# A change to a kernel

A Trainium2 kernel in raw Bass. Each change is traced through the code before it is run; then its result is given, and at the end why.

## The inputs

From the reference program:

~~~python
D_MODEL = 1024
BATCH = 1
SEQ = 256
DEPTH = 2
GRID_W = 64
CTX_LEN = 256
N_MIXERS = 4
GROUP_W = D_MODEL // N_MIXERS
MIX_W = N_MIXERS * GROUP_W
HEAD_DIM = 64
N_FOURIER = GROUP_W // HEAD_DIM
N_DIFF = GROUP_W // HEAD_DIM
DIFF_QK = HEAD_DIM // 2
DIFF_V = HEAD_DIM
N_NA = GROUP_W // HEAD_DIM
NA_KH_MAX = 8
NA_KW = 16
N_GMLP = GROUP_W // HEAD_DIM
CHUNK = 128
D_FF = 2816
CONV_W = 3
ROPE_BASE = 10000.0
Q_BLOCK = 128
EPS = 1e-6
IN_W = GROUP_W + 3 * GROUP_W + 3 * GROUP_W + 2 * GROUP_W
N_MIXERS_2 = 3
D_FF_2 = 4 * D_MODEL
NORM_EPS = 1e-6
DN_K_HEADS = 8
DN_V_HEADS = 16
DN_HEAD_K = 128
DN_HEAD_V = 128
DN_GROUP = DN_V_HEADS // DN_K_HEADS
DN_K_DIM = DN_K_HEADS * DN_HEAD_K
DN_V_DIM = DN_V_HEADS * DN_HEAD_V
DN_QKV_DIM = 2 * DN_K_DIM + DN_V_DIM
DN_IN_DIM = DN_QKV_DIM + DN_V_DIM + 4 * DN_V_HEADS
SHORT_CONV = 5
DN_CHUNK = 64
GLA_HEADS = 4
GLA_K_DIM = D_MODEL // 2
GLA_V_DIM = D_MODEL
GLA_HEAD_K = GLA_K_DIM // GLA_HEADS
GLA_HEAD_V = GLA_V_DIM // GLA_HEADS
def setup_inputs(seed=0):
    out = dict(first_inputs(seed))
    for name, value in second_inputs(seed + 1).items():
        if name != "x":
            out[name + "_2"] = value
    return out
def setup_inputs(seed=0):
    import zlib
    import numpy as np
    out = dict(_drawn_inputs(seed))
    spreads = {}
    factors = {'g_mix': 8.0,
     'g_ffn': 5.98,
     'diff_qn': 8.0,
     'diff_kn': 8.0,
     'diff_subln': 38.549,
     'na_qn': 8.0,
     'na_kn': 8.0,
     'na_rpb': 64.0,
     'gmlp_norm': 8.0,
     'gmlp_b': 8.0,
     'ffn_conv_b': 6.5,
     'norm_mix_g_2': 6.658,
     'norm_ffn_g_2': 17.456,
     'dn_norm_g_2': 26.63,
     'gla_gate_b2_2': 6.503,
     'gla_norm_g_2': 48.032}
    for name, (base, spread) in spreads.items():
        noise = np.random.default_rng([zlib.crc32(name.encode()), seed]).standard_normal(out[name].shape)
        drawn = base * np.exp(spread * noise) if base else spread * noise
        out[name] = jnp.asarray(drawn.astype(out[name].dtype))
    for name, factor in factors.items():
        out[name] = (out[name] * factor).astype(out[name].dtype)
    return out
~~~

## The kernel

This version passes the check below. Parts that the changes do not touch are left out, as marked.

~~~python
import math
from contextlib import ExitStack
import numpy as np
import concourse.bass as bass
from concourse import mybir
F32 = mybir.dt.float32
ALU = mybir.AluOpType
ACT = mybir.ActivationFunctionType
AX = mybir.AxisListType
D = 1024
KT = D // 128
SEQ = 256
TOK = 2 * SEQ
DEPTH = 2
GRID_W = 64
EPS = 1e-6
RING = 4
CHUNK_COLS = 256
CHUNK = KT * CHUNK_COLS
D_FF = 2816
FT = D_FF // 128
PAIRS = FT // 2
D_FF2 = 4096
FT2 = D_FF2 // 128
# ... lines 25 to 32 left out
    at, out = 0, {}
# ... lines 34 to 45 left out
VEC = _offsets(VEC_SIZES)
C1_SIZES = [("blk32", 128), ("blk64", 128), ("rope", 128), ("cos", 256), ("sin", 256), ("dft_n", 1024),
            ("dft_c", 128), ("dft_s", 128), ("namask", 64)]
C1 = _offsets(C1_SIZES)
# ... lines 50 to 62 stand in the diff
    ctx = ExitStack()
    with ctx:
        def sb(name, cols):
            return ctx.enter_context(nc.sbuf_tensor(name, [128, cols], F32))
# ... lines 67 to 69 left out
        x_sb = sb("x_sb", KT * TOK)
        h_sb = sb("h_sb", KT * TOK)
        arena = sb("arena", 28672)
        vec = sb("vec", VEC["end"])
# ... lines 74 to 90 stand in the diff
        def v(name, n=1, at=0):
            return vec[:, VEC[name] + at:VEC[name] + at + n]
# ... lines 93 to 98 left out
        def spread(ap, n, axis):
            ap = ap.unsqueeze(axis)
            shape = list(ap.shape)
            shape[axis] = n
            return ap.to_broadcast(shape)
        P = area(0, 18 * 512, s=18)
# ... lines 105 to 116 left out
        act1 = area(0, FT * 512, k=FT)
        Z = area(FT * 512, 2048, q=4)
# ... lines 119 to 125 stand in the diff
                    scores_ready max_ready exp_done weights_ready wt_psum wt_ready o_ready o_copied
                    sub_sq sub_sum sub_rinv y_ready
                    z_init conv_done sig_tanh act_ready x_done""")
        slot_sem = [S[f"slot{i}"] for i in range(RING)]
        n_chunks = t["stream"].shape[0]
        at = {"chunk": 0, "result": 0}
        sched = {}
        def plan(name, chunks, results):
            sched[name] = (at["chunk"], at["result"])
            at["chunk"] += chunks
# ... lines 136 to 144 stand in the diff
        if BLOCKS == 2:
            plan_second(plan)
# ... lines 147 to 149 left out
        second = SecondBlock(B) if BLOCKS == 2 else None
# ... lines 151 to 203 stand in the diff
                    rho = 2 * c + half
                    if rho >= 4:
                        pe.wait_ge(S["bank_free"], r0 + rho - 3)
                    slot = (n0 + c) % RING
                    if c in TOKEN_MAJOR:
# ... lines 209 to 214 stand in the diff
                    else:
# ... lines 216 to 222 stand in the diff
                for g in range(groups):
                    arrived(pe, n)
                    for half in range(2):
                        rho = 2 * cp + half
                        if g == 0 and rho >= 4:
                            pe.wait_ge(S["bank_free"], r0 + rho - 3)
                        k_products(pe, bank(rho % 4)[:, 0:tok],
# ... lines 230 to 237 stand in the diff
                dve.wait_ge(S["products"], 2 * (n0 + cp * groups + groups - 1) + half + 1)
# ... lines 239 to 247 stand in the diff
                g = u0 + u
                if u >= 2:
                    pe.wait_ge(S["exp_done"], g - 1)
                keys = P[:, (4 if kind == "diff" else 10) + hd // 2, st * SEQ:TOK]
                queries = P[:, (2 if kind == "diff" else 8) + hd // 2, st * SEQ + qt * 128:st * SEQ + qt * 128 + 128]
                width, count = (32, 2) if kind == "diff" else (64, 1)
                for c in range(count):
                    p = (hd % 2) * 64 + c * 32
                    ins = pe.matmul(bank(2 * (u % 2) + c)[:, 0:TOK - st * SEQ], queries[p:p + width], keys[p:p + width],
                                    start=True, stop=True)
                ins.then_inc(S["scores_ready"], 1)
# ... lines 259 to 269 left out
            def values(u):
# ... lines 271 to 275 left out
                nk = 4 - 2 * st
                vs = 6 if kind == "diff" else 12
# ... lines 278 to 325 stand in the diff
                g = u0 + u
# ... lines 327 to 336 left out
            def copy_wt(u):
# ... lines 338 to 342 left out
                nk = 4 - 2 * st
                act.copy(WT[:, u % 2, 0:nk, :], bank(4 + u % 2)[:, 0:nk * 128].rearrange("p (k q) -> p k q", k=nk))\
                   .then_inc(S["wt_ready"], 1)
            n = len(units)
# ... lines 347 to 356 stand in the diff
                kind, st, hd, qt = units[u]
# ... lines 358 to 413 left out
        def pe_mixers1(pe, li):
# ... lines 415 to 455 left out
            for i in range(2):
# ... lines 457 to 462 stand in the diff
            return act.activation(dst, dst, ACT.Exp, scale=-0.5)
        def act_mixers1(act, li):
            n0, r0 = sched[f"1in{li}"]
# ... lines 466 to 575 left out
            dve.drain().then_inc(S["y_ready"], 1)
# ... lines 577 to 583 stand in the diff
                    rho = 2 * c + half
                    free = r0 + rho - 3
# ... lines 586 to 599 stand in the diff
            with act.Fori(0, PAIRS) as j:
                for q in range(4):
                    act.wait_ge(S["products"], 4 * j + (2 * n0 + q + 1))
                    if q == 0:
                        act.wait_ge(S["act_ready"], j + (PAIRS * li + 1))
                    col = VEC[f"conv{li}"] + 4 * q
# ... lines 606 to 610 left out
        def dve_ffn1(dve, li):
            streams = 2 if li < DEPTH - 1 else 1
            tok = streams * SEQ
            with dve.Fori(0, PAIRS) as j:
# ... lines 615 to 628 left out
                dve.tensor_scalar(e, e, 0.5, 0.5, ALU.mult, ALU.add)
# ... lines 630 to 666 stand in the diff
        def _(sp):
            for n in range(RING):
                sp.dma_start(ring[:, n * CHUNK:(n + 1) * CHUNK], t["stream"][n]).then_inc(slot_sem[n], 16)
# ... lines 670 to 682 left out
        def _(act):
# ... lines 684 to 689 left out
            def load_nab(li):
                rpb = t["rpb"]
                for hd in range(4):
                    for qt in range(2):
                        for r in range(2):
                            row = 7 - (2 * qt + r)
                            off = ((li * 4 + hd) * GRID_W * RPB_H + row) * RPB_W + 15
                            src = bass.AP(tensor=rpb.tensor, offset=off,
# ... lines 698 to 701 left out
            act.activation(silu_c[:, :], v("c", 4 * KT), ACT.Tanh, scale=0.5).then_inc(S["silu_tanh"], 1)
# ... lines 703 to 715 stand in the diff
        @block.vector
        def _(dve):
            dve.memset(eps, EPS)
# ... lines 719 to 734 stand in the diff
# ... lines 735 to 737 left out
        def _(pe):
            pe.wait_ge(S["loaded_vec"], 48)
# ... lines 740 to 751 stand in the diff
        @block.gpsimd
        def _(pool):
# ... lines 754 to 757 left out
QKV_CHUNKS = 16
Z_CHUNKS = 8
DN_HEADS = 16
UP2_CHUNKS = D_FF2 // CHUNK_COLS
# ... lines 762 to 764 left out
ORDER = ((2, 3, 0, 1), (3, 2, 1, 0))
LAST = (DELTA_C - 1, 0)
def plan_second(plan):
    plan("2qkv", QKV_CHUNKS, 2 * QKV_CHUNKS)
    plan("2z", Z_CHUNKS, 2 * Z_CHUNKS)
    plan("2out0", OUT_CHUNKS * 2, KT)
    plan("2up0", UP2_CHUNKS, 2 * UP2_CHUNKS)
# ... lines 772 to 778 stand in the diff
    plan("2down1", OUT_CHUNKS * 4, KT)
# ... lines 780 to 786 stand in the diff
# ... lines 787 to 796 left out
        area = self.b["area"]
# ... lines 798 to 808 left out
# ... lines 809 to 815 stand in the diff
            for c in range(RING):
                b["arrived"](pe, n0 + c, i)
                for half in range(2):
                    rho = 2 * c + half
# ... lines 820 to 826 stand in the diff
            for i in range(4):
                ins = pe.matmul(self.b["bank"](4 + i), self.b["ones"][:, :], self.buf[i], start=True, stop=True)
# ... lines 829 to 834 left out
    def dve_norms(self, dve, inst, batches, src, scalar):
        for g in range(batches):
            part = src[:, 2048 * g:2048 * (g + 1)]
            dve.drain()
            dve.tensor_tensor(self.b["area"](24576, 2048), part, part, ALU.mult).then_inc(self.S2["l_sq"], 1)
            dve.wait_ge(self.S2["l_rinv"], inst + g + 1)
            dve.scalar_tensor_tensor(part, part, scalar(g), self.b["area"](26624, 2048), ALU.mult, ALU.mult)
        dve.drain()
# ... lines 843 to 850 stand in the diff
# ... lines 851 to 876 left out
        b, T, bank, ident = self.b, self.S2, self.b["bank"], self.b["ident"]
# ... lines 878 to 936 left out
    def act_delta(self, act):
        b, S, T = self.b, self.b["S"], self.S2
        bank = b["bank"]
        n0, r0 = b["sched"]["2qkv"]
# ... lines 941 to 959 left out
        act.activation(self.t1, self.t1, ACT.Ln, bias=1.0)
# ... lines 961 to 970 left out
        with act.Fori(0, 4) as i:
            for c in range(4):
                for d in range(2):
                    S_, M, AT, QE, KTL, D_, DT, Y = self.buf[8 * d:8 * d + 8]
# ... lines 975 to 978 left out
                for d in range(2):
                    DT = self.buf[8 * d + 6]
                    act.wait_ge(T[f"dt_psum{d}"], 4 * i + (c + 1))
                    act.copy(DT, bank(4 * d)).then_inc(T[f"dt_ready{d}"], 1)
                for d in range(2):
                    Y = self.buf[8 * d + 7]
# ... lines 985 to 991 stand in the diff
                act.wait_ge(S["products"], 4 * j + (2 * n0 + q + 1))
                if q == 0:
                    act.wait_ge(T["z_ready"], j + 1)
                act.activation(Z[:, q, :], bank(q), ACT.Tanh, scale=0.5).then_inc(T["z_tanh"], 1)
    def pool_delta(self, pool):
# ... lines 997 to 999 left out
        with pool.Fori(0, 4) as i:
# ... lines 1001 to 1006 left out
            for c in range(4):
                for d in range(2):
                    S_, M, AT, QE, KTL, D_, DT, Y = self.buf[8 * d:8 * d + 8]
# ... lines 1010 to 1020 left out
                    pool.tensor_tensor(at, at, self.b["spread"](self.tri(d), 4, 1), ALU.mult)
# ... lines 1022 to 1024 left out
                        pool.tensor_tensor(qe, qe, self.b["spread"](q, 2, 1), ALU.mult)
                    pool.drain().then_inc(T[f"masked{d}"], 1)
    def dve_delta(self, dve):
        b, S, T = self.b, self.b["S"], self.S2
        bank, spread, small, vec = b["bank"], b["spread"], b["small"], b["vec"]
# ... lines 1030 to 1053 left out
        rows = self.gates[:, 640:704]
# ... lines 1055 to 1072 left out
        with dve.Fori(0, 4) as i:
# ... lines 1074 to 1080 stand in the diff
            for q in range(4):
# ... lines 1082 to 1091 left out
        bank, spread, small = b["bank"], b["spread"], b["small"]
# ... lines 1093 to 1126 left out
            dve.scalar_tensor_tensor(heads(D_), heads(D_), -1.0, spread(b["ident"][:, :], 4, 1), ALU.mult, ALU.add)\
# ... lines 1128 to 1165 left out
        area, h_sb = self.b["area"], self.b["h_sb"]
# ... lines 1167 to 1169 left out
        self.go = area(8192, 2048, m=8)
# ... lines 1171 to 1181 left out
    def pe_gla(self, pe):
        b, S, T = self.b, self.b["S"], self.S2
# ... lines 1184 to 1190 stand in the diff
            for half in range(2):
                rho = 2 * c + half
                if r0 + rho >= 4:
                    pe.wait_ge(S["bank_free"], r0 + rho - 3)
                if 4 <= c < 8:
# ... lines 1196 to 1200 left out
                    ins.then_inc(S["products"], 1)
# ... lines 1202 to 1208 stand in the diff
# ... lines 1209 to 1268 left out
        for hd in range(4):
            for vt in range(2):
                ins = pe.matmul(bank(4, 2)[:, hd * 256:(hd + 1) * 256], b["ones"][:, :], sq[:, hd, vt, :],
# ... lines 1272 to 1278 stand in the diff
        self.gla_views()
        n0, r0 = b["sched"]["2gla"]
        for rho in range(2 * GLA_CHUNKS):
# ... lines 1282 to 1300 left out
        act.activation(L, L, ACT.Ln, bias=1.0).then_inc(T["lg_ln"], 1)
# ... lines 1302 to 1337 left out
    def dve_gla(self, dve):
        b, S, T = self.b, self.b["S"], self.S2
        bank, spread, small = b["bank"], b["spread"], b["small"]
        self.gla_views()
        n0, r0 = b["sched"]["2gla"]
# ... lines 1343 to 1360 left out
        dve.scalar_tensor_tensor(b["area"](10240, 4096), b["area"](10240, 4096), 0.0, b["area"](21504, 4096),
                                 ALU.min, ALU.subtract)
# ... lines 1363 to 1403 left out
                        dve.tensor_tensor(heads(AT), scores, spread(b["ident"][:, :], 4, 1), ALU.mult)\
# ... lines 1405 to 1430 left out
        go = b["area"](8192, 2048)
        dve.tensor_tensor(b["area"](21504, 2048), go, go, ALU.mult).then_inc(T["or_sq"], 1)
# ... lines 1433 to 1436 left out
                                     b["area"](23552, 1024, h=4), ALU.mult, ALU.mult)
# ... lines 1438 to 1450 stand in the diff
        with act.Fori(0, UP2_CHUNKS // 2) as j:
            for q in range(4):
# ... lines 1453 to 1466 stand in the diff
        b["pe_norm"](pe, 4)
        self.pe_delta(pe)
# ... lines 1469 to 1487 stand in the diff
        self.views()
        act.wait_ge(T["arena_free"], 1)
        act.dma_start(b["x"][:, :, SEQ:TOK], t["ctx2"].rearrange("p (k c) -> p k c", k=KT)).then_inc(T["loaded_c2"], 16)
        act.dma_start(self.c2[:, :], t["c2"]).then_inc(T["loaded_c2"], 16)
        act.dma_start(self.kst[:, 0:512], t["w_ab"]).then_inc(T["loaded_c2"], 16)
        act.dma_start(b["small"][:, 64:96], t["a_log"]).then_inc(T["loaded_c2"], 16)
# ... lines 1494 to 1513 stand in the diff
        self.pool_delta(pool)
        if LAYERS2 == 2:
            self.pool_gla(pool)
    def dve(self, dve):
# ... lines 1518 to 1536 stand in the diff
    j, i = np.indices((128, 128))
# ... lines 1538 to 1570 left out
def _chunks(wt):
    K, N = wt.shape
    groups = -(-K // D)
    if groups * D != K:
        full = np.zeros((groups * D, N), wt.dtype)
        full[:K] = wt
        wt = full
    a = wt.reshape(groups, KT, 128, N // CHUNK_COLS, CHUNK_COLS).transpose(3, 0, 2, 1, 4)
    return a.reshape(-1, 128, CHUNK)
# ... lines 1580 to 1591 left out
    tok = np.arange(SEQ)
# ... lines 1593 to 1601 left out
    norm = 1.0 / math.sqrt(SEQ * HEAD)
# ... lines 1603 to 1610 left out
def layout(i, BLOCKS=2):
# ... lines 1612 to 1619 stand in the diff
        stream.append(_chunks(up))
# ... lines 1621 to 1623 left out
    for li in range(DEPTH):
# ... lines 1625 to 1628 left out
        dq, dk, nq, nk = (rep(i[n][li]) for n in ("diff_qn", "diff_kn", "na_qn", "na_kn"))
        vecs += [_cols(i["b_ada"][li]), _cols(i["g_mix"][li]), _cols(i["g_ffn"][li]), conv,
                 dq, dq, dk, dk, nq, nq, nk, nk, rep(i["diff_subln"][li]), _cols(i["gmlp_norm"][li])]
    for li in range(DEPTH):
# ... lines 1633 to 1662 left out
~~~

## The check

Each version is built for the chip and then run in the instruction-level simulator with its race detector on. The run must end, and the outputs must be finite and agree with the reference within bounds. A version can fail by a data race, a semaphore race, a deadlock, NaN or inf, wrong values, a read of memory that it has not written, or a refusal by the build. The simulator fills memory that was never written with NaN and refuses most reads of bytes that still belong to an earlier tile.

## Change 1, to the kernel above

~~~diff
--- before.py
+++ after.py
@@ -50,13 +50,13 @@
 D1_SIZES = [("lam0", 128), ("lam1", 128), ("ws0", 512), ("ws1", 512), ("gb0", 256), ("gb1", 256)]
 D1 = _offsets(D1_SIZES)
 ADA_CHUNKS = 6 * D // CHUNK_COLS
-ADA_GROUPS = ADA_CHUNKS // 2
 IN1_CHUNKS = 9
 OUT_CHUNKS = D // CHUNK_COLS
 UP_CHUNKS = 2 * D_FF // CHUNK_COLS
 FT_GROUPS = -(-FT // KT)
-BLOCK1_CHUNKS = ADA_CHUNKS + IN1_CHUNKS + OUT_CHUNKS + UP_CHUNKS + OUT_CHUNKS * FT_GROUPS
-NEXT_ADA = ("1ada1", "2ada0")
+MIX_ADA = 2 * D // CHUNK_COLS
+ADA_PARTS = {"ada_first": (0, MIX_ADA), "ada_next0": (MIX_ADA, 2 * ADA_CHUNKS),
+             "ada_next1": (2 * ADA_CHUNKS, 3 * ADA_CHUNKS), "ada_last": (3 * ADA_CHUNKS, 4 * ADA_CHUNKS)}
 SLOT_ORDER = "fourier q k v q k v u v"
 TOKEN_MAJOR = (0, 3, 6, 8)
 def build_program(nc, t, out, BLOCKS=2):
@@ -74,17 +74,20 @@
         ones = sb("ones", 128)
         ident = sb("ident", 128)
         silu_c = sb("silu_c", 4 * KT)
-        mods = sb("mods", 96)
-        amul = sb("amul", 4 * KT)
+        silu_w = sb("silu_w", 2 * KT * 32)
+        rows = sb("rows", 512)
+        sel = sb("sel", 2)
+        mods = sb("mods", 4 * 96)
+        amul = sb("amul", 4 * 4 * KT)
         rinv = sb("rinv", TOK)
         small = sb("small", 128)
         psum = ctx.enter_context(nc.psum_tensor("psum", [128, 8 * 512], F32))
         w = ring[:, :].rearrange("p (r k c) -> p r k c", r=RING, k=KT)
         x = x_sb[:, :].rearrange("p (k t) -> p k t", k=KT)
         h = h_sb[:, :].rearrange("p (k t) -> p k t", k=KT)
-        silu = silu_c[:, :].rearrange("p (b k s) -> p b k s", b=2, k=KT)
-        mod = mods[:, :].rearrange("p (m s) -> p m s", s=2)
-        a_mul = amul[:, :].rearrange("p (n k s) -> p n k s", n=2, k=KT)
+        silu = silu_w[:, :].rearrange("p (b k s) -> p b k s", b=2, k=KT)
+        mod = mods[:, :].rearrange("p (l m s) -> p l m s", l=4, s=2)
+        a_mul = amul[:, :].rearrange("p (l n k s) -> p l n k s", l=4, n=2, k=KT)
         eps = small[:, 0:1]
         def bank(b, n=1):
             return psum[:, b * 512:(b + n) * 512]
@@ -119,7 +122,7 @@
         ZE = area(FT * 512 + 2048, 1024, q=2)
         assert FT * 512 + 3072 <= 20480
         S = sems("""slot0 slot1 slot2 slot3 products bank_free loaded_vec loaded_x loaded_c1 loaded_nab
-                    silu_tanh silu_ready ada_copied ada_turned next_copied next_turned mods_ready stored
+                    silu_tanh silu_ready ada_copied ada_turned mods_ready stored
                     n_sq n_sum n_rinv n_normed h_ready
                     g_in g_tanh g_done qk_sq qk_sum qk_rinv qk_normed rot_ready qk_ready lam_in lam_exp
                     f_cols f_copied f_rows gm_sq gm_rinv gm_ready gm_prod gm_done
@@ -136,9 +139,10 @@
             at["result"] += results
         for li in range(DEPTH):
             if li == 0:
-                plan("1ada0", ADA_CHUNKS, 0)
+                plan("ada_first", MIX_ADA, 0)
             plan(f"1in{li}", IN1_CHUNKS, 2 * IN1_CHUNKS)
-            plan(NEXT_ADA[li], ADA_CHUNKS, 0)
+            first, end = ADA_PARTS[f"ada_next{li}"]
+            plan(f"ada_next{li}", end - first, 0)
             plan(f"1out{li}", OUT_CHUNKS, KT)
             plan(f"1up{li}", UP_CHUNKS, 2 * UP_CHUNKS)
             plan(f"1down{li}", OUT_CHUNKS * FT_GROUPS, KT)
@@ -151,53 +155,65 @@
         def arrived(pe, n, extra=None):
             value = 16 * (n // RING + 1)
             pe.wait_ge(slot_sem[n % RING], value if extra is None else 16 * extra + value)
-        def k_products(pe, out_ap, lhs, rhs, nk=KT, first=True, last=True):
+        def k_products(pe, out_ap, lhs, rhs, nk=KT, first=True, last=True, ready=None):
             for k in range(nk):
+                if ready is not None:
+                    pe.wait_ge(S["h_ready"], ready + k + 1)
                 ins = pe.matmul(out_ap, lhs(k), rhs(k), start=first and k == 0, stop=last and k == nk - 1)
             ins.then_inc(S["products"], 1)
-        def pe_ada(pe, name, blk, inst):
-            n0, _ = sched[name]
-            if inst == 0:
+        def ada_at(name, i):
+            first, end = ADA_PARTS[name]
+            return sched[name][0] + i, first + i
+        def pe_ada(pe, name, i):
+            n, a = ada_at(name, i)
+            if a == 0:
                 pe.wait_ge(S["silu_ready"], 1)
-            def turn(g):
-                pe.wait_ge(S["ada_copied"], ADA_GROUPS * inst + g + 1)
-                rows = h_sb[0:2, 512 * (g % 2):512 * (g % 2) + 512]
-                for m in range(4):
-                    ins = pe.transpose(bank(6)[:, 2 * (4 * g + m):2 * (4 * g + m) + 2], rows[:, 128 * m:128 * (m + 1)],
-                                       ident[0:2, 0:2])
-                ins.then_inc(S["ada_turned"], 1)
-            for g in range(ADA_GROUPS):
-                if g >= 2:
-                    pe.wait_ge(S["ada_copied"], ADA_GROUPS * inst + g - 1)
-                for c in range(2):
-                    n = n0 + 2 * g + c
-                    arrived(pe, n)
-                    for half in range(2):
-                        for k in range(half * KT // 2, (half + 1) * KT // 2):
-                            ins = pe.matmul(bank(4 + g % 2)[0:2, c * 256:(c + 1) * 256], silu[:, blk, k, :],
-                                            w[:, n % RING, k, :], start=k == 0, stop=k == KT - 1)
-                        ins.then_inc(S["products"], 1)
-                if g >= 1:
-                    turn(g - 1)
-            turn(ADA_GROUPS - 1)
-        def act_ada(act, name, inst):
-            n0, _ = sched[name]
-            for g in range(ADA_GROUPS):
-                act.wait_ge(S["products"], 2 * n0 + 4 * (g + 1))
-                if g >= 2:
-                    act.wait_ge(S["ada_turned"], ADA_GROUPS * inst + g - 1)
-                act.copy(h_sb[0:2, 512 * (g % 2):512 * (g % 2) + 512], bank(4 + g % 2)[0:2, :])\
-                   .then_inc(S["ada_copied"], 1)
-        def pe_norm(pe, k):
-            pe.wait_ge(S["n_sq"], k + 1)
+            elif i > 0:
+                pe_turn(pe, a - 1)
+            arrived(pe, n)
+            for half in range(2):
+                for j in range(4):
+                    k = 4 * half + j
+                    ins = pe.matmul(bank(7)[32 * j:32 * (j + 1), 0:256], silu[:, a // (2 * ADA_CHUNKS), k, :],
+                                    w[:, n % RING, k, :], start=half == 0, stop=half == 1)
+                ins.then_inc(S["products"], 1)
+        def turned(l, m0=0, m1=48):
+            at = 256 + 96 * (l % 2)
+            return bank(7)[:, at + 2 * m0:at + 2 * m1]
+        def pe_turn(pe, a):
+            pe.wait_ge(S["ada_copied"], a + 1)
+            l, c = divmod(a, ADA_CHUNKS)
+            for m in range(2):
+                ins = pe.matmul(turned(l, 2 * c + m, 2 * c + m + 1), rows[:, 256 * (a % 2) + 128 * m:256 * (a % 2) + 128 * (m + 1)],
+                                sel[:, :], start=True, stop=True)
+            ins.then_inc(S["ada_turned"], 1)
+        def pe_ada_all(pe, name):
+            first, end = ADA_PARTS[name]
+            for i in range(end - first):
+                pe_ada(pe, name, i)
+            pe_turn(pe, end - 1)
+        def act_ada(act, name, i):
+            n, a = ada_at(name, i)
+            act.wait_ge(S["products"], 2 * (n + 1))
+            if a >= 2:
+                act.wait_ge(S["ada_turned"], a - 1)
+            act.copy(rows[:, 256 * (a % 2):256 * (a % 2) + 256], bank(7)[:, 0:256]).then_inc(S["ada_copied"], 1)
+        def act_ada_all(act, name):
+            first, end = ADA_PARTS[name]
+            for i in range(end - first):
+                act_ada(act, name, i)
+        def pe_norm_part(pe, k, kt, cols):
+            pe.wait_ge(S["n_sq"], KT * k + kt + 1)
+            ins = pe.matmul(bank(5)[:, 0:cols], ones[:, :], h[:, kt, 0:cols], start=kt == 0, stop=kt == KT - 1)
+            if kt == KT - 1:
+                ins.then_inc(S["n_sum"], 1)
+        def pe_norm(pe, k, cols=TOK):
             for kt in range(KT):
-                ins = pe.matmul(bank(5), ones[:, :], h[:, kt, :], start=kt == 0, stop=kt == KT - 1)
-            ins.then_inc(S["n_sum"], 1)
+                pe_norm_part(pe, k, kt, cols)
         def in1_tokens(li, c):
             return SEQ if li == DEPTH - 1 and c in (1, 4, 7) else TOK
         def pe_in1(pe, li):
             n0, r0 = sched[f"1in{li}"]
-            pe.wait_ge(S["h_ready"], KT * (2 * li + 1))
             for c in range(IN1_CHUNKS):
                 arrived(pe, n0 + c)
                 for half in range(2):
@@ -209,6 +225,8 @@
                         for tt in range(2):
                             tok = half * SEQ + tt * 128
                             for k in range(KT):
+                                if rho == 0 and tt == 0:
+                                    pe.wait_ge(S["h_ready"], KT * 2 * li + k + 1)
                                 ins = pe.matmul(bank(rho % 4)[:, tt * 256:(tt + 1) * 256], h[:, k, tok:tok + 128],
                                                 w[:, slot, k, :], start=k == 0, stop=k == KT - 1)
                         ins.then_inc(S["products"], 1)
@@ -216,7 +234,7 @@
                         tok = in1_tokens(li, c)
                         k_products(pe, bank(rho % 4)[:, 0:tok], lambda k: w[:, slot, k, half * 128:(half + 1) * 128],
                                    lambda k: h[:, k, 0:tok])
-        def pe_residual(pe, name, src, groups, kts, tok):
+        def pe_residual(pe, name, src, groups, kts, tok, norm=None):
             n0, r0 = sched[name]
             n = n0
             for cp in range(OUT_CHUNKS):
@@ -230,8 +248,12 @@
                                    lambda k: w[:, n % RING, k, half * 128:(half + 1) * 128],
                                    lambda k: src[:, g * KT + k, 0:tok],
                                    nk=min(KT, kts - g * KT), first=g == 0, last=g == groups - 1)
+                        if norm is not None and g == groups - 1 and rho >= 1:
+                            pe_norm_part(pe, norm, rho - 1, tok)
                     n += 1
-        def dve_residual(dve, name, groups, gate, streams):
+            if norm is not None:
+                pe_norm_part(pe, norm, KT - 1, tok)
+        def dve_residual(dve, name, groups, gate, streams, l, norm=False):
             n0, r0 = sched[name]
             for rho in range(KT):
                 cp, half = divmod(rho, 2)
@@ -239,9 +261,12 @@
                 for s in range(streams):
                     part = x[:, rho, s * SEQ:(s + 1) * SEQ]
                     ins = dve.scalar_tensor_tensor(part, bank(rho % 4)[:, s * SEQ:(s + 1) * SEQ],
-                                                   mod[:, gate * KT + rho, s:s + 1], part, ALU.mult, ALU.add)
+                                                   mod[:, l, gate * KT + rho, s:s + 1], part, ALU.mult, ALU.add)
                 ins.then_inc(S["bank_free"], 1)
-            dve.drain()
+                dve.drain()
+                if norm:
+                    part = x[:, rho, 0:streams * SEQ]
+                    dve.tensor_tensor(h[:, rho, 0:streams * SEQ], part, part, ALU.mult).then_inc(S["n_sq"], 1)
         def pe_attention(pe, li, units, u0):
             def scores(u):
                 kind, st, hd, qt = units[u]
@@ -278,48 +303,29 @@
                 p = (hd % 2) * 64
                 for k in range(nk):
                     kt = 2 * st + k
-                    ins = pe.matmul(bank(6)[p:p + 64, 0:128],
-                                    P[:, vs + kt // 2, (kt % 2) * 256 + hd * 64:(kt % 2) * 256 + hd * 64 + 64],
+                    ins = pe.matmul(bank(6)[:, 0:128],
+                                    P[:, vs + kt // 2, (kt % 2) * 256 + (hd // 2) * 128:(kt % 2) * 256 + (hd // 2) * 128 + 128],
                                     WT[:, u % 2, k, :], start=k == 0, stop=k == nk - 1)
                 ins.then_inc(S["o_ready"], 1)
             n = len(units)
+            ada = f"ada_next{li}"
+            scores(0)
             for u in range(n + 2):
-                if u < n:
-                    scores(u)
+                if u + 1 < n:
+                    scores(u + 1)
+                adas = next_ada_at(li, u, n)
+                for i in adas[:1]:
+                    pe_ada(pe, ada, i)
                 if 1 <= u <= n:
                     transposes(u - 1)
                 if u >= 2:
                     values(u - 2)
-                for idx in next_ada_at(u, n):
-                    pe_next_ada(pe, li, idx)
-            pe_next_ada(pe, li, ADA_CHUNKS)
-        def next_ada_at(u, units):
-            per = -(-ADA_CHUNKS // units)
-            return range(min(per * u, ADA_CHUNKS), min(per * (u + 1), ADA_CHUNKS))
-        def pe_next_ada(pe, li, idx):
-            n = sched[NEXT_ADA[li]][0] + idx
-            at = ADA_CHUNKS * li + idx
-            rows, turned = bank(7)[0:2, 0:256], bank(7)[:, 256:352]
-            if idx >= 1:
-                pe.wait_ge(S["next_copied"], at)
-                for m in range(2):
-                    col = 4 * (idx - 1) + 2 * m
-                    ins = pe.transpose(turned[:, col:col + 2],
-                                       h_sb[0:2, 256 * ((idx - 1) % 2) + 128 * m:256 * ((idx - 1) % 2) + 128 * (m + 1)],
-                                       ident[0:2, 0:2])
-                ins.then_inc(S["next_turned"], 1)
-            if idx < ADA_CHUNKS:
-                arrived(pe, n)
-                for half in range(2):
-                    for k in range(half * KT // 2, (half + 1) * KT // 2):
-                        ins = pe.matmul(rows, silu[:, li, k, :], w[:, n % RING, k, :], start=k == 0, stop=k == KT - 1)
-                    ins.then_inc(S["products"], 1)
-        def act_next_ada(act, li, idx):
-            n = sched[NEXT_ADA[li]][0] + idx
-            act.wait_ge(S["products"], 2 * (n + 1))
-            if idx >= 2:
-                act.wait_ge(S["next_turned"], ADA_CHUNKS * li + idx - 1)
-            act.copy(h_sb[0:2, 256 * (idx % 2):256 * (idx % 2) + 256], bank(7)[0:2, 0:256]).then_inc(S["next_copied"], 1)
+                for i in adas[1:]:
+                    pe_ada(pe, ada, i)
+            pe_turn(pe, ADA_PARTS[ada][1] - 1)
+        def next_ada_at(li, u, units):
+            first, end = ADA_PARTS[f"ada_next{li}"]
+            return list(range(min(u, units) * (end - first) // units, min(u + 1, units) * (end - first) // units))
         def act_attention(act, li, units, u0):
             def exponentials(u):
                 kind, st, hd, qt = units[u]
@@ -347,10 +353,13 @@
             for u in range(n + 1):
                 if u < n:
                     exponentials(u)
+                adas = next_ada_at(li, u, n)
+                for i in adas[:1]:
+                    act_ada(act, f"ada_next{li}", i)
                 if u >= 1:
                     copy_wt(u - 1)
-                for idx in next_ada_at(u, n):
-                    act_next_ada(act, li, idx)
+                for i in adas[1:]:
+                    act_ada(act, f"ada_next{li}", i)
         def dve_attention(dve, li, units, u0):
             neg_lam = small[:, 4:5]
             def maxima(u):
@@ -457,6 +466,8 @@
                 ins = pe.matmul(bank(4 + i), c1("blk64"), SCR[:, i * 512:(i + 1) * 512], start=True, stop=True)
             ins.then_inc(S["sub_sum"], 1)
             pe.wait_ge(S["y_ready"], li + 1)
+        def act_log_exp_set(act):
+            act.preload_act_table_set("natural_log_exp_and_others")
         def act_rsqrt(act, dst, src, scale):
             act.activation(dst, src, ACT.Ln, bias=eps, scale=scale)
             act.drain()
@@ -577,7 +588,6 @@
         def pe_ffn1(pe, li):
             tok = TOK if li < DEPTH - 1 else SEQ
             n0, r0 = sched[f"1up{li}"]
-            pe.wait_ge(S["h_ready"], KT * (2 * li + 2))
             def up(i, c):
                 arrived(pe, n0 + c, i)
                 for half in range(2):
@@ -586,14 +596,14 @@
                     pe.wait_ge(S["bank_free"], free if i is None else 2 * RING * i + free)
                     k_products(pe, bank(rho % 4)[:, 0:tok],
                                lambda k: w[:, (n0 + c) % RING, k, half * 128:(half + 1) * 128],
-                               lambda k: h[:, k, 0:tok])
+                               lambda k: h[:, k, 0:tok], ready=KT * (2 * li + 1) if rho == 0 else None)
             with pe.Fori(0, UP_CHUNKS // RING) as i:
                 for c in range(RING):
                     up(i, c)
             for c in range(UP_CHUNKS // RING * RING, UP_CHUNKS):
                 up(None, c)
             pe.wait_ge(S["act_ready"], PAIRS * (li + 1) + 1)
-            pe_residual(pe, f"1down{li}", act1, FT_GROUPS, FT, tok)
+            pe_residual(pe, f"1down{li}", act1, FT_GROUPS, FT, tok, 2 if li == 0 else None)
         def act_ffn1(act, li):
             tok = TOK if li < DEPTH - 1 else SEQ
             n0, r0 = sched[f"1up{li}"]
@@ -630,37 +640,39 @@
                 dve.drain()
                 dve.tensor_tensor(act1[:, bass.ds(2 * j, 2), 0:tok], e, Z[:, 2:4, 0:tok], ALU.mult)\
                    .then_inc(S["act_ready"], 1)
-            dve_residual(dve, f"1down{li}", FT_GROUPS, 5, streams)
-        def act_norm(act, k, part):
-            act.wait_ge(S["n_sum"], k + 1)
-            act_rsqrt(act, rinv[:, :], bank(5), 1.0 / D).then_inc(S["n_rinv"], 1)
+            dve_residual(dve, f"1down{li}", FT_GROUPS, 5, streams, li, li == 0)
+        def act_norm(act, use, l, part, norm=None, streams=2):
+            if norm is not None:
+                act_log_exp_set(act)
+                act.wait_ge(S["n_sum"], norm + 1)
+                act_rsqrt(act, rinv[:, 0:streams * SEQ], bank(5)[:, 0:streams * SEQ], 1.0 / D).then_inc(S["n_rinv"], 1)
             for kt in range(KT):
-                act.wait_ge(S["n_normed"], KT * k + kt + 1)
-                for s in range(2):
+                act.wait_ge(S["n_normed"], KT * use + kt + 1)
+                for s in range(streams):
                     hp = h[:, kt, s * SEQ:(s + 1) * SEQ]
-                    ins = act.activation(hp, hp, ACT.Identity, scale=a_mul[:, part, kt, s:s + 1],
-                                         bias=mod[:, 3 * part * KT + kt, s:s + 1])
+                    ins = act.activation(hp, hp, ACT.Identity, scale=a_mul[:, l, part, kt, s:s + 1],
+                                         bias=mod[:, l, 3 * part * KT + kt, s:s + 1])
                 ins.then_inc(S["h_ready"], 1)
-        def dve_norm(dve, k):
-            dve.drain()
-            dve.tensor_tensor(h_sb[:, :], x_sb[:, :], x_sb[:, :], ALU.mult).then_inc(S["n_sq"], 1)
-            dve.wait_ge(S["n_rinv"], k + 1)
+        def dve_squares(dve):
             for kt in range(KT):
-                dve.tensor_tensor(h[:, kt, :], x[:, kt, :], rinv[:, :], ALU.mult).then_inc(S["n_normed"], 1)
-        def dve_mods(dve, k, bias, gains):
-            if k in (1, 2):
-                dve.wait_ge(S["next_turned"], ADA_CHUNKS * k)
-                turned = bank(7)[:, 256:352]
-            else:
-                dve.wait_ge(S["ada_turned"], ADA_GROUPS * (1 + k // 3))
-                turned = bank(6)[:, 0:96]
-            dve.tensor_tensor(mod, turned.rearrange("p (m s) -> p m s", s=2), spread(v(bias, 48), 2, 2), ALU.add)
-            dve.drain()
-            for i, g in enumerate(gains):
-                dve.tensor_scalar(a_mul[:, i, :, :], mod[:, (1 + 3 * i) * KT:(2 + 3 * i) * KT, :], 1.0, None, ALU.add)
-                dve.drain()
-                dve.tensor_tensor(a_mul[:, i, :, :], a_mul[:, i, :, :], spread(v(g, KT), 2, 2), ALU.mult)
-            dve.drain().then_inc(S["mods_ready"], 1)
+                dve.tensor_tensor(h[:, kt, :], x[:, kt, :], x[:, kt, :], ALU.mult).then_inc(S["n_sq"], 1)
+        def dve_norm(dve, norm=None, streams=2):
+            if norm is not None:
+                dve.wait_ge(S["n_rinv"], norm + 1)
+            for kt in range(KT):
+                dve.tensor_tensor(h[:, kt, 0:streams * SEQ], x[:, kt, 0:streams * SEQ], rinv[:, 0:streams * SEQ],
+                                  ALU.mult).then_inc(S["n_normed"], 1)
+        def dve_mods(dve, l, bias, m0, m1):
+            dve.wait_ge(S["ada_turned"], l * ADA_CHUNKS + m1 // 2)
+            dve.tensor_tensor(mod[:, l, m0:m1, :], turned(l, m0, m1).rearrange("p (m s) -> p m s", s=2),
+                              spread(v(bias, m1 - m0, m0), 2, 2), ALU.add)
+            dve.drain()
+        def dve_gain(dve, l, part, g):
+            a = a_mul[:, l, part, :, :]
+            dve.tensor_scalar(a, mod[:, l, (1 + 3 * part) * KT:(2 + 3 * part) * KT, :], 1.0, None, ALU.add)
+            dve.drain()
+            dve.tensor_tensor(a, a, spread(v(g, KT), 2, 2), ALU.mult)
+            dve.drain()
         B.update(locals())
         block = ctx.enter_context(nc.Block())
         @block.sync
@@ -703,13 +715,14 @@
             load_nab(0)
             for li in range(DEPTH):
                 if li == 0:
-                    act_ada(act, "1ada0", 0)
-                act.wait_ge(S["mods_ready"], li + 1)
-                if li > 0:
+                    act_ada_all(act, "ada_first")
+                    act.wait_ge(S["mods_ready"], 1)
+                else:
                     load_nab(li)
-                act_norm(act, 2 * li, 0)
+                act_norm(act, 2 * li, li, 0, 2 * li)
                 act_mixers1(act, li)
-                act_norm(act, 2 * li + 1, 1)
+                act.wait_ge(S["mods_ready"], 2 + li)
+                act_norm(act, 2 * li + 1, li, 1, 2 * li + 1, 2 if li < DEPTH - 1 else 1)
                 act_ffn1(act, li)
             if second:
                 second.act(act)
@@ -719,16 +732,34 @@
             dve.drain().then_inc(S["act_ready"], 1)
             dve.wait_ge(S["silu_tanh"], 1)
             dve.tensor_scalar(silu_c[:, :], silu_c[:, :], 0.5, 0.5, ALU.mult, ALU.add)
-            dve.drain()
-            dve.tensor_tensor(silu_c[:, :], silu_c[:, :], v("c", 4 * KT), ALU.mult).then_inc(S["silu_ready"], 1)
+            dve.memset(silu_w[:, :], 0.0)
+            dve.tensor_reduce(sel[:, :], ident[:, :].rearrange("p (j c) -> p c j", j=4)[:, 0:2, :], AX.X, ALU.add)
+            dve.drain()
+            dve.tensor_tensor(silu[:, :, :, 0:2], silu_c[:, :].rearrange("p (b k s) -> p b k s", b=2, k=KT),
+                              v("c", 4 * KT).rearrange("p (b k s) -> p b k s", b=2, k=KT), ALU.mult)\
+               .then_inc(S["silu_ready"], 1)
             dve.wait_ge(S["loaded_x"], 16)
+            dve_squares(dve)
+            dve_mods(dve, 0, "b_ada0", 0, 2 * KT)
+            dve_gain(dve, 0, 0, "g_mix0")
+            dve.drain().then_inc(S["mods_ready"], 1)
             for li in range(DEPTH):
                 streams = 2 if li < DEPTH - 1 else 1
-                dve_mods(dve, li, f"b_ada{li}", (f"g_mix{li}", f"g_ffn{li}"))
                 dve_norm(dve, 2 * li)
                 dve_mixers1(dve, li)
-                dve_residual(dve, f"1out{li}", 1, 2, streams)
-                dve_norm(dve, 2 * li + 1)
+                if li == 0:
+                    dve_mods(dve, 0, "b_ada0", 2 * KT, 48)
+                    dve_gain(dve, 0, 1, "g_ffn0")
+                    dve_mods(dve, 1, "b_ada1", 0, 48)
+                    dve_gain(dve, 1, 0, "g_mix1")
+                    dve_gain(dve, 1, 1, "g_ffn1")
+                else:
+                    dve_mods(dve, 2, "ada_b_20", 0, 48)
+                    dve_gain(dve, 2, 0, "norm_mix_20")
+                    dve_gain(dve, 2, 1, "norm_ffn_20")
+                dve.drain().then_inc(S["mods_ready"], 1)
+                dve_residual(dve, f"1out{li}", 1, 2, streams, li, True)
+                dve_norm(dve, 2 * li + 1, streams)
                 dve_ffn1(dve, li)
             if second:
                 second.dve(dve)
@@ -740,12 +771,14 @@
             for li in range(DEPTH):
                 tok = TOK if li < DEPTH - 1 else SEQ
                 if li == 0:
-                    pe_ada(pe, "1ada0", 0, 0)
-                pe_norm(pe, 2 * li)
+                    for i in range(MIX_ADA):
+                        if i == MIX_ADA - 2:
+                            pe_norm(pe, 0)
+                        pe_ada(pe, "ada_first", i)
+                    pe_turn(pe, MIX_ADA - 1)
                 pe_in1(pe, li)
                 pe_mixers1(pe, li)
-                pe_residual(pe, f"1out{li}", y, 1, KT, tok)
-                pe_norm(pe, 2 * li + 1)
+                pe_residual(pe, f"1out{li}", y, 1, KT, tok, 2 * li + 1)
                 pe_ffn1(pe, li)
             if second:
                 second.pe(pe)
@@ -772,7 +805,7 @@
     plan("2down0", OUT_CHUNKS * 4, KT)
     if LAYERS2 == 1:
         return
-    plan("2ada1", ADA_CHUNKS, 0)
+    plan("ada_last", ADA_CHUNKS, 0)
     plan("2gla", GLA_CHUNKS, 2 * GLA_CHUNKS)
     plan("2out1", OUT_CHUNKS, KT)
     plan("2up1", UP2_CHUNKS, 2 * UP2_CHUNKS)
@@ -780,7 +813,6 @@
 class SecondBlock:
     def __init__(self, b):
         self.b = b
-        self.norm1, self.mods1 = 7, 3
         self.c2 = b["sb"]("c2", C2["end"])
         self.gates = b["sb"]("gates", 6 * 128)
         self.kst = b["sb"]("kst", 1024)
@@ -809,7 +841,7 @@
     def lev(self, d, level):
         at = C2[f"lev{d}"] + 128 * level
         return self.c2[:, at:at + 128]
-    def pe_tiles(self, pe, name, chunks, tok):
+    def pe_tiles(self, pe, name, chunks, tok, use):
         b = self.b
         n0, r0 = b["sched"][name]
         with pe.Fori(0, chunks // RING) as i:
@@ -820,7 +852,7 @@
                     pe.wait_ge(b["S"]["bank_free"], 2 * RING * i + (r0 + rho - 3))
                     b["k_products"](pe, b["bank"](rho % 4)[:, 0:tok],
                                     lambda k: b["w"][:, (n0 + c) % RING, k, half * 128:(half + 1) * 128],
-                                    lambda k: b["h"][:, k, 0:tok])
+                                    lambda k: b["h"][:, k, 0:tok], ready=KT * use if rho == 0 else None)
     def pe_norms(self, pe, inst, batches):
         for g in range(batches):
             pe.wait_ge(self.S2["l_sq"], inst + g + 1)
@@ -843,8 +875,7 @@
     def pe_delta(self, pe):
         b, S, T = self.b, self.b["S"], self.S2
         bank, h = b["bank"], b["h"]
-        pe.wait_ge(S["h_ready"], KT * 5)
-        self.pe_tiles(pe, "2qkv", QKV_CHUNKS, TOK)
+        self.pe_tiles(pe, "2qkv", QKV_CHUNKS, TOK, 4)
         pe.wait_ge(T["loaded_c2"], 80)
         wab = self.kst[:, 0:512].rearrange("p (k c) -> p k c", k=KT)
         for tt in range(4):
@@ -985,7 +1016,7 @@
                     act.wait_ge(T[f"vn{d}"], 4 * i + (c + 1))
                     act.copy(Y, bank(4 * d)).then_inc(T[f"vr{d}"], 1)
         self.act_norms(act, 4, 4, 1.0 / 128)
-        b["act_norm"](act, 5, 0)
+        b["act_norm"](act, 5, 2, 0)
         n0, r0 = b["sched"]["2z"]
         with act.Fori(0, Z_CHUNKS // 2) as j:
             for q in range(4):
@@ -1074,7 +1105,7 @@
             for c in range(4):
                 self.dve_delta_step(dve, i, c)
         self.dve_norms(dve, 4, 4, b["arena"][:, 8192:16384], lambda g: b["v"]("dn_norm"))
-        b["dve_norm"](dve, 5)
+        b["dve_norm"](dve)
         n0, r0 = b["sched"]["2z"]
         dve.drain().then_inc(T["z_ready"], 1)
         with dve.Fori(0, Z_CHUNKS // 2) as j:
@@ -1184,7 +1215,6 @@
         bank, h, w, ident = b["bank"], b["h"], b["w"], b["ident"]
         self.gla_views()
         n0, r0 = b["sched"]["2gla"]
-        pe.wait_ge(S["h_ready"], KT * (self.norm1 + 1))
         for c in range(GLA_CHUNKS):
             b["arrived"](pe, n0 + c)
             slot = (n0 + c) % RING
@@ -1202,7 +1232,7 @@
                 else:
                     tok = TOK if c < 4 else SEQ
                     b["k_products"](pe, bank(rho % 4)[:, 0:tok], lambda k: w[:, slot, k, half * 128:(half + 1) * 128],
-                                    lambda k: h[:, k, 0:tok])
+                                    lambda k: h[:, k, 0:tok], ready=KT * 7 if rho == 0 else None)
         pe.wait_ge(T["loaded_c2"], 80 + 48)
         wl = self.kst[:, 0:256].rearrange("p (k c) -> p k c", k=KT)
         for d in range(2):
@@ -1272,7 +1302,7 @@
                                 start=vt == 0, stop=vt == 1)
         ins.then_inc(T["or_sum"], 1)
         pe.wait_ge(T["oy_ready"], 1)
-        b["pe_residual"](pe, "2out1", self.go, 1, KT, SEQ)
+        b["pe_residual"](pe, "2out1", self.go, 1, KT, SEQ, 7)
     def act_gla(self, act):
         b, S, T = self.b, self.b["S"], self.S2
         bank = b["bank"]
@@ -1438,13 +1468,12 @@
         dve.drain()
         dve.tensor_tensor(go, go, b["area"](16384, 2048), ALU.mult)
         dve.drain().then_inc(T["oy_ready"], 1)
-        b["dve_residual"](dve, "2out1", 1, 2, 1)
-    def pe_ffn(self, pe, li, norm, tok):
+        b["dve_residual"](dve, "2out1", 1, 2, 1, 3, True)
+    def pe_ffn(self, pe, li, use, tok, norm=None):
         b, S, T = self.b, self.b["S"], self.S2
-        pe.wait_ge(S["h_ready"], KT * (norm + 1))
-        self.pe_tiles(pe, f"2up{li}", UP2_CHUNKS, tok)
+        self.pe_tiles(pe, f"2up{li}", UP2_CHUNKS, tok, use)
         pe.wait_ge(T["sq2"], UP2_CHUNKS // 2 * (li + 1))
-        b["pe_residual"](pe, f"2down{li}", b["area"](0, FT2 * 512, k=FT2), 4, FT2, tok)
+        b["pe_residual"](pe, f"2down{li}", b["area"](0, FT2 * 512, k=FT2), 4, FT2, tok, norm)
     def act_ffn(self, act, li, tok):
         b, S, T = self.b, self.b["S"], self.S2
         n0, r0 = b["sched"][f"2up{li}"]
@@ -1453,14 +1482,14 @@
                 act.wait_ge(S["products"], 4 * j + (2 * n0 + q + 1))
                 act.activation(b["arena"][:, bass.ds(2048 * j + 512 * q, tok)], b["bank"](q)[:, 0:tok], ACT.Relu)\
                    .then_inc(S["bank_free"], 1)
-    def dve_ffn(self, dve, li, tok, streams):
+    def dve_ffn(self, dve, li, tok, streams, norm=False):
         b, S, T = self.b, self.b["S"], self.S2
         n0, r0 = b["sched"][f"2up{li}"]
         with dve.Fori(0, UP2_CHUNKS // 2) as j:
             dve.wait_ge(S["bank_free"], 4 * j + (r0 + 4))
             a = b["arena"][:, bass.ds(2048 * j, 2048)].rearrange("p (q t) -> p q t", q=4)[:, :, 0:tok]
             dve.tensor_tensor(a, a, a, ALU.mult).then_inc(T["sq2"], 1)
-        b["dve_residual"](dve, f"2down{li}", 4, 5, streams)
+        b["dve_residual"](dve, f"2down{li}", 4, 5, streams, 2 + li, norm)
     def pe(self, pe):
         b, S = self.b, self.b["S"]
         self.views()
@@ -1469,19 +1498,14 @@
         for d in range(2):
             pe.wait_ge(self.S2[f"done{d}"], 17)
         self.pe_norms(pe, 4, 4)
-        b["pe_norm"](pe, 5)
-        pe.wait_ge(S["h_ready"], KT * 6)
-        self.pe_tiles(pe, "2z", Z_CHUNKS, TOK)
+        self.pe_tiles(pe, "2z", Z_CHUNKS, TOK, 5)
         pe.wait_ge(self.S2["z_ready"], Z_CHUNKS // 2 + 1)
-        b["pe_residual"](pe, "2out0", self.o, 2, 16, TOK)
-        b["pe_norm"](pe, 6)
-        self.pe_ffn(pe, 0, 6, TOK)
+        b["pe_residual"](pe, "2out0", self.o, 2, 16, TOK, 5)
+        self.pe_ffn(pe, 0, 6, TOK, 6)
         if LAYERS2 == 2:
-            b["pe_ada"](pe, "2ada1", 1, 1)
-            b["pe_norm"](pe, self.norm1)
+            b["pe_ada_all"](pe, "ada_last")
             self.pe_gla(pe)
-            b["pe_norm"](pe, self.norm1 + 1)
-            self.pe_ffn(pe, 1, self.norm1 + 1, SEQ)
+            self.pe_ffn(pe, 1, 8, SEQ)
     def act(self, act):
         b, S, T = self.b, self.b["S"], self.S2
         t = b["t"]
@@ -1494,20 +1518,20 @@
         act.dma_start(b["small"][:, 96:128], t["dt_bias"]).then_inc(T["loaded_c2"], 16)
         act.wait_ge(T["loaded_c2"], 80)
         act.wait_ge(S["mods_ready"], 3)
-        b["act_norm"](act, 4, 0)
+        b["act_norm"](act, 4, 2, 0, 4)
         self.act_delta(act)
-        b["act_norm"](act, 6, 1)
+        b["act_norm"](act, 6, 2, 1, 5)
         self.act_ffn(act, 0, TOK)
         if LAYERS2 == 2:
-            b["act_ada"](act, "2ada1", 1)
-            act.wait_ge(S["mods_ready"], self.mods1 + 1)
+            b["act_ada_all"](act, "ada_last")
+            act.wait_ge(S["mods_ready"], 4)
             act.wait_ge(T["arena_free"], 2)
             act.dma_start(self.kst[:, 0:256], t["w_low"]).then_inc(T["loaded_c2"], 16)
             act.dma_start(b["arena"][0:16, 19456:20480], t["gate_w2"]).then_inc(T["loaded_c2"], 16)
             act.dma_start(b["area"](18432, 1024), t["gate_b2"]).then_inc(T["loaded_c2"], 16)
-            b["act_norm"](act, self.norm1, 0)
+            b["act_norm"](act, 7, 3, 0, 6)
             self.act_gla(act)
-            b["act_norm"](act, self.norm1 + 1, 1)
+            b["act_norm"](act, 8, 3, 1, 7, 1)
             self.act_ffn(act, 1, SEQ)
     def pool(self, pool):
         self.views()
@@ -1518,19 +1542,22 @@
         b, S, T = self.b, self.b["S"], self.S2
         self.views()
         dve.drain().then_inc(T["arena_free"], 1)
-        b["dve_mods"](dve, 2, "ada_b_20", ("norm_mix_20", "norm_ffn_20"))
         dve.wait_ge(T["loaded_c2"], 80)
+        b["dve_squares"](dve)
         b["dve_norm"](dve, 4)
         self.dve_delta(dve)
-        b["dve_residual"](dve, "2out0", 2, 2, 2)
-        b["dve_norm"](dve, 6)
-        self.dve_ffn(dve, 0, TOK, 2)
+        b["dve_residual"](dve, "2out0", 2, 2, 2, 2, True)
+        b["dve_norm"](dve, 5)
+        self.dve_ffn(dve, 0, TOK, 2, True)
         if LAYERS2 == 2:
-            b["dve_mods"](dve, self.mods1, "ada_b_21", ("norm_mix_21", "norm_ffn_21"))
+            b["dve_mods"](dve, 3, "ada_b_21", 0, 48)
+            b["dve_gain"](dve, 3, 0, "norm_mix_21")
+            b["dve_gain"](dve, 3, 1, "norm_ffn_21")
+            dve.drain().then_inc(S["mods_ready"], 1)
             dve.drain().then_inc(T["arena_free"], 1)
-            b["dve_norm"](dve, self.norm1)
+            b["dve_norm"](dve, 6)
             self.dve_gla(dve)
-            b["dve_norm"](dve, self.norm1 + 1)
+            b["dve_norm"](dve, 7, 1)
             self.dve_ffn(dve, 1, SEQ, 1)
         dve.drain().then_inc(S["x_done"], 1)
 def _constants2():
@@ -1612,8 +1639,11 @@
     stream = []
     for li in range(DEPTH):
         if li == 0:
-            stream.append(_chunks(i["w_ada"][0]))
+            ada = _chunks(i["w_ada"][0])
+            stream.append(ada[:MIX_ADA])
         stream.append(_chunks(i["w_in"][li]))
+        if li == 0:
+            stream.append(ada[MIX_ADA:])
         stream.append(_chunks(i["w_ada"][1] if li == 0 else i["ada_w_2"][0]))
         stream.append(_chunks(i["w_out"][li]))
         up = i["ffn_up"][li].reshape(D, 2, PAIRS, 256).transpose(0, 2, 1, 3).reshape(D, 2 * D_FF)
~~~

### Trace

1. Hunks in order.
- Constants: `ADA_GROUPS` and `NEXT_ADA` give way to `ADA_PARTS`; `ADA_CHUNKS` is 24, so the parts are (0,8), (8,48), (48,72), (72,96).
- Buffers: `silu_w` 512, `rows` 512, `sel` 2, `mods` 96 to 384, `amul` 32 to 128 columns.
- Semaphores `next_copied` and `next_turned` go. Plans are renamed and resized.
- `pe_ada`, `pe_turn`, `act_ada`: four 32-column tiles in bank 7, then a selecting matmul. `pe_norm_part` uses bank 5.
- Residual: squares and norm sums are interleaved. `h_ready` is waited for per k.
- Attention: `scores(u + 1)` is issued early; values fill 128 partitions of bank 6.
- Norms, mods and gains are split; layer 1 FFN uses one stream. `load_nab(1)` moves.
- Second block: norm and use numbers; use 5 keeps the old `rinv`. `layout` reorders the stream.

2. Does the stream match the plans? The order is `ada[:8]`, `w_in[0]`, `ada[8:]` (16), `w_ada[1]` (24), then `w_out[0]`. The plan gives 8, 9, 40, then out. Layer 1 has `ada_next1` with 24 chunks of `ada_w_2[0]`. The silu index is `a // 48`: 0 up to a=47, then 1, as before. Each chunk still gives two `products`. This matches.

3. Is the ada arithmetic right? For `half` 0, j=0..3 uses k=0..3 with start; `half` 1 adds k=4..7 into the same `bank(7)[32*j:32*(j+1), 0:256]`. By the Trainium skill's PSUM page a start clears bits over the bank and the written quadrants only, so start at j=1 does not touch quadrant 0. Turns write columns 256..447 as single start-stop groups, and never between the two halves. Partition 32j+s holds a partial sum for s. `sel[p,c]` sums `ident[p,32j+c]`, which is 1 where p mod 32 is c. The matmul therefore sums four partials into `[128, 2]`. The output partitions 0/32/64/96 are legal column tiles by the TensorE page.

4. Who writes the new operands? `silu_w` gets a memset, then a drain, then columns 0:2, then `silu_ready`; PE waits for that at a=0. `sel` is reduced before the same drain. Its source `ident` relies on what ACT waited for before `silu_tanh`; those lines are left out. `rows` has all 128 partitions written by `act.copy`, zeros included, before `ada_copied`.

5. Bank 7 and `rows` by hand. a=0: products, copy (waits `2*(n+1)`), count 1. a=1: `pe_turn(0)` waits for 1, then writes. a=2: ACT waits `ada_turned` 1, and half 0 of `rows` is free. Middle, a=30: ACT waits 29, meaning turns 0..28 are done. At a=8 there is no turn first, but `pe_turn(7)` ended the first part. Could DVE read turned columns during PE writes? The first `dve_mods` waits for 8, and PE next writes bank 7 in `pe_mixers1`, behind `mods_ready` through `h_ready`. The layer 0 and 1 reads follow `dve_mixers1`, whose subnorm follows PE's `sub_sum`, issued after attention's final turn. Turned areas are 256..351 and 352..447, so layer 1 does not overwrite layer 0.

6. Can attention deadlock? Trip u=0: scores 0 and 1. Trip u=5: `scores(6)` waits for `exp_done` up to unit 4, which is also the unit whose banks it reuses. ACT at trip 5 does `exponentials(5)`, whose scores came a trip earlier, then the first ada, then `copy_wt(4)`. PE does the first ada, whose turn needs a copy ACT made in trip 4 or earlier, then `transposes(4)`. The second ada waits for a copy ACT makes before `copy_wt(4)`. The last trips have empty ada lists on both sides, and the final turn needs only a copy already queued. No cycle appears in the printed order.

7. Values: columns `(hd // 2) * 128` of width 128 put the even head on partitions 0..63 and the odd head on 64..127, so `p:p+64` is still the wanted head. The largest end column is 256+128+128=512. The `o_copied` wait is in omitted lines; if it permits alternate halves to overlap, this would race. No printed line settles it.

8. Norm numbering. Squares: 0 initial, 1 `1out0`, 2 `1down0`, 3 `1out1`, 4 before delta, 5 `2out0`, 6 `2down0`, 7 `2out1`. PE uses 0, 1, 2, 3, 4, 5, 6, 7 at the same places, and ACT and DVE likewise. Uses run 0..8, with use 5 lacking a norm. `h_ready` bases: in1 0 and 16, up 8 and 24, qkv 32, z 40, 2up 48, gla 56, last up 64. These equal `KT` times the use.

9. Residual by hand. rho=0: PE product, DVE update, drain, square, `n_sq`. rho=1: PE product, then part 0 waits for `8k+1`. DVE needs only rho 0's product for that. The last, rho=7, is summed after the loop. With groups=3 or 4, DVE's threshold for half 0 is met before PE waits. Does a square overwrite `h` still being read? The up or in matmuls precede the first down or out product on PE, and MATMULs complete in order by the TensorE page. `y`'s placement is left out; `o` and `go` lie in the arena. Bank 5 was last read by ACT before `y_ready` or `oy_ready`.

10. `pe_in1` has no `bank_free` wait for rho<4. In layer 1 its first `h_ready` follows `n_rinv`, hence all squares, hence all residual reads of banks 0..3. That closes it. In Fori bodies rho is 0 once in each trip, and after the first trip the wait is already met.

11. Mods. Increments are 1 initial, 2 layer 0, 3 layer 1, 4 last; ACT waits 1, 2, 3, 3, 4. Gate 2 reads m 16..23, written by `dve_mods(0, 16..48)` before `1out0`. Does `load_nab(1)` overtake layer 0 readers? ACT already waited for `mods_ready` 2, after `dve_mixers1(0)` and a drain, so DVE's readers are finished. FFN reaches only below 20480 by the assert; the table's place is omitted.

12. Use 5: x is unchanged between norm 4 and the z projection, so the kept `rinv` has the right value unless an omitted delta line writes it. `act_norms` has its inverse at `area(26624, 2048)` instead. `dve_norms` ends with a drain before `h` is rewritten. One stream in layer 1 and the last FFN is consistent: PE reads 0:256 only, and the second half of x is reloaded before norm 4.

13. Space grows by 1410 columns, 5640 bytes per partition. The total cannot be formed since `VEC`, `C2` and other buffers are omitted. `preload_act_table_set` takes a set holding both Ln and Exp; the Trainium skill does not say whether that builder call exists.

14. No fault follows from the printed lines. The riskiest new access is DVE squaring into `h` while PE is still in the residual; `dve.wait_ge(S["products"], ...)` closes it, with `n_sq` ordering the sum. What remains is the omitted `o_copied` wait, the omitted layout and SBUF space. The forecast is a pass.

Verdict before the run: it passes the check (chance of passing: 77 in 100).

### Result

The version passed the check. It also gave the right result on a Trainium2 chip.

## Why change 1 passed

A near version failed with a data race:

~~~text
PsumBankConflict: PSUM bank conflict (core 0): DVE READ(psum) and the earlier PE WRITE(psum) both use PSUM bank 7, partitions 0-31, and nothing orders them: the earlier instruction is PE instruction #7505 and engine DVE is only synchronized with PE instructions through #7500.
Prior Instruction I-9972 :  PE Matmult out=[dt.float32@psum_set+3584:[[4096, 32], [1, 256]]] in=[dt.float32@ring_set+7168:[[8192, 128], [1, 256]], dt.float32@silu_w_set+384:[[512, 128], [1, 32]]] start_tensor_calc=False stop_tensor_calc=True tile_size=(128, 32) tile_position=(0, 0) 
[cut]
~~~

From that version to this one:

~~~diff
--- before.py
+++ after.py
@@ -169,5 +169,5 @@
             if a == 0:
                 pe.wait_ge(S["silu_ready"], 1)
-            else:
+            elif i > 0:
                 pe_turn(pe, a - 1)
             arrived(pe, n)
~~~

The count of turns is the fragile part. Each `pe_turn` increments `ada_turned` once. `dve_mods` reads bank 7 behind `dve.wait_ge(S["ada_turned"], l * ADA_CHUNKS + m1 // 2)`, so the wait holds only if every chunk is turned exactly once. Each part ends with its own last turn: `pe_turn(pe, MIX_ADA - 1)`, `pe_turn(pe, ADA_PARTS[ada][1] - 1)` or `pe_turn(pe, end - 1)`. `elif i > 0:` keeps the next part from repeating it.

With the near version's `else:`, a = 8, 48 and 72 turn chunks 7, 47 and 71 again. By `ada_last` the count is 3 too high, so the wait for 96 can be met by the turn of chunk 92, with three chunks' turns still due. The message names a PE write to bank 7, ring slot 3, k = 4, second silu half. That fits chunk a = 93 (n = 251, slot 3), whose products directly follow the turn of chunk 92: its k = 4 matmul is the fifth after that turn, as #7505 is after #7500. The DVE read is likely `dve_mods(dve, 3, ...)`; the message prints no operand for it. In the passing version count 96 is the turn of chunk 95, which is PE's last ada write there. The PSUM skill page says that two engines in one bank and quadrant at once raise a hardware error. The near version on a chip: not run.

The trace in hindsight. The forecast was right. Step 5 decided it: "At a=8 there is no turn first, but `pe_turn(7)` ended the first part", with its exact counts. It did not carry the count to a = 48 and 72 or to the wait for 96 of `dve_mods(dve, 3, ...)`, where the near version likely broke. Step 9 is false in "Bank 5 was last read by ACT before `y_ready` or `oy_ready`": for `1down0` the last reader is norm 1's `act_rsqrt`, after `y_ready`, for `2down0` it is norm 5's, and for `2out0` it is `act_norms(act, 4, 4, ...)`; `n_rinv` and then `h_ready` order the first two before PE's next sums, `l_rinv` and then `h_ready` the third. Steps 4, 7, 11, 12 and 13 rested partly on left-out lines. The result settles for this program the `o_copied` doubt, the space, and that `preload_act_table_set` exists.

To carry over. When a sequence that increments a counting semaphore is cut into parts with a lagging step, count that step at each part boundary, and compare the total with every absolute wait, down to the last part.
